# A change to a kernel

A Trainium2 kernel in Tile. Each change is traced through the code before it is run; then its result is given, and at the end why.

## The inputs

From the reference program:

~~~python
D_MODEL = 1024
BATCH = 1
SEQ = 1024
DEPTH = 1
ATT_HEADS = 8
ATT_HEAD_DIM = 64
ATT_WIDTH = ATT_HEADS * ATT_HEAD_DIM
ATT_PATTERNS = ((128, 1), (512, 4), (2048, 16))
ATT_BLOCK = 128
SSD_HEADS = 8
SSD_HEAD_DIM = 64
SSD_WIDTH = SSD_HEADS * SSD_HEAD_DIM
SSD_GROUPS = 2
SSD_STATE = 128
SSD_CHUNK = 128
SSD_CONV_CH = SSD_WIDTH + 2 * SSD_GROUPS * SSD_STATE
DT_MIN = 0.001
DT_MAX = 0.1
LRU_WIDTH = 512
LRU_BLOCKS = 8
LRU_BLOCK_W = LRU_WIDTH // LRU_BLOCKS
LRU_C = 8.0
CONV_WIDTH = 4
D_MIX = ATT_WIDTH + SSD_WIDTH + LRU_WIDTH
IN_COLS = 3 * ATT_WIDTH + SSD_WIDTH + SSD_CONV_CH + SSD_HEADS + 2 * LRU_WIDTH
D_FF = ((8 * D_MODEL + 3 * 256 - 1) // (3 * 256)) * 256
NORM_EPS = 1e-6
SSD_NORM_EPS = 1e-5
kernel_name = 'hybrid_dilated_attn_ssd_rglru_block'
~~~

The reference program's inputs, by name, type and shape:

~~~text
x: float32 [1, 1024, 1024]
norm_mix: float32 [1, 1024]
w_in: float32 [1, 1024, 4104]
ssd_conv_w: float32 [1, 4, 1024]
ssd_conv_b: float32 [1, 1024]
ssd_dt_bias: float32 [1, 8]
ssd_a_log: float32 [1, 8]
ssd_d: float32 [1, 8]
ssd_norm: float32 [1, 512]
lru_conv_w: float32 [1, 4, 512]
lru_conv_b: float32 [1, 512]
lru_wa: float32 [1, 8, 64, 64]
lru_ba: float32 [1, 512]
lru_wx: float32 [1, 8, 64, 64]
lru_bx: float32 [1, 512]
lru_lambda: float32 [1, 512]
w_out: float32 [1, 1536, 1024]
norm_ffn: float32 [1, 1024]
w_gate: float32 [1, 1024, 2816]
w_up: float32 [1, 1024, 2816]
w_down: float32 [1, 2816, 1024]
norm_final: float32 [1024]
~~~

## The kernel

This version passes the check below.

~~~python
from contextlib import ExitStack
import concourse.bass as bass
import concourse.tile as tile
from concourse import mybir
from concourse._compat import with_exitstack
F32 = mybir.dt.float32
F32R = mybir.dt.float32r
AF = mybir.ActivationFunctionType
ALU = mybir.AluOpType
AX = mybir.AxisListType
PSUM = bass.MemoryType.PSUM
DRAM = bass.MemoryType.DRAM
P = 128
S = 1024
H2 = 512
KD = 8
NH = 8
NFF = 22
PC = {}
_o = 0
for _n, _w in (("g_mix", 8), ("g_ffn", 8), ("g_fin", 8), ("scw", 32), ("scb", 8), ("lcw", 16), ("lcb", 4),
               ("lba", 4), ("lbx", 4), ("lam", 4), ("snorm", 4), ("dskip", 4), ("dtb", 8), ("alog", 8)):
    PC[_n] = (_o, _w)
    _o += _w
NPC = _o
@with_exitstack
def tile_hybrid_block(ctx: ExitStack, tc: tile.TileContext, xT, w_in, w_dt, w_out, w_gu, w_dn, lru_g, prm,
                      c_ident, c_tri, c_sel, c_last, c_alibi, outT, probe=None, stop=None):
    nc = tc.nc
    V, A, G, T = nc.vector, nc.scalar, nc.gpsimd, nc.tensor
    dma = nc.sync.dma_start
    const = ctx.enter_context(tc.tile_pool(name="const", bufs=1))
    hp = ctx.enter_context(tc.tile_pool(name="hp", bufs=16))
    ep = ctx.enter_context(tc.tile_pool(name="ep", bufs=4))
    wp = ctx.enter_context(tc.tile_pool(name="wp", bufs=2))
    sm = ctx.enter_context(tc.tile_pool(name="sm", bufs=2))
    dr = ctx.enter_context(tc.tile_pool(name="dr", bufs=1, space=DRAM))
    psm = ctx.enter_context(tc.tile_pool(name="psm", bufs=2, space=PSUM))
    pctx = ExitStack()
    ps2 = pctx.enter_context(tc.tile_pool(name="ps2", bufs=2, space=PSUM))
    ps1 = pctx.enter_context(tc.tile_pool(name="ps1", bufs=2, space=PSUM))
    def slot(pool, tag, dt=F32, bufs=None):
        return pool.tile([P, S], dt, name=tag, tag=tag, bufs=bufs)
    def ev():
        return slot(ep, "e")
    def f(ap):
        return ap.bitcast(F32)
    def sub(eng, out, a, b):
        eng.tensor_tensor(out=out, in0=a, in1=b, op=ALU.subtract)
    def mul(eng, out, a, b):
        eng.tensor_tensor(out=out, in0=a, in1=b, op=ALU.mult)
    def add(eng, out, a, b):
        eng.tensor_tensor(out=out, in0=a, in1=b, op=ALU.add)
    def act(out, in_, func, **kw):
        A.activation(out=out, in_=in_, func=func, **kw)
    def split(src, hi, lo, le=None):
        act(hi, src, AF.Copy)
        sub(le or V, lo, src, f(hi))
    wcount = [0]
    def wload(src, n=S):
        st = wp.tile([P, S], F32, name="wst", tag="wst", bufs=2)
        dma(out=st[:, :n], in_=src)
        hi = wp.tile([P, S], F32R, name="whi", tag="whi")
        lo = wp.tile([P, S], F32R, name="wlo", tag="wlo")
        wcount[0] += 1
        split(st[:, :n], hi[:, :n], lo[:, :n], G if wcount[0] % 3 == 0 else V)
        return hi, lo
    def proj_unit(ps, whi, wlo, ahi, alo, nk, half, first=True, last=True):
        sl = slice(half * H2, half * H2 + H2)
        n, tot = 0, 3 * nk
        for k in range(nk):
            ws = slice(k * P, k * P + P)
            for w, a in ((whi, ahi[k]), (whi, alo[k]), (wlo, ahi[k])):
                T.matmul(ps, lhsT=w[:, ws], rhs=a[:, sl], start=(first and n == 0), stop=(last and n == tot - 1))
                n += 1
    pr = const.tile([P, NPC], F32, name="pr")
    def pc(name, i=0, n=1, rows=slice(0, P)):
        o, w = PC[name]
        return pr[rows, o + i:o + i + n]
    ident = const.tile([P, P], F32, name="ident")
    tri = const.tile([P, P], F32, name="tri")
    elast = const.tile([P, P], F32, name="elast")
    ones = const.tile([P, P], F32, name="ones")
    rB = const.tile([P, S], F32, name="rB", tag="rB")
    V.memset(ones, 1.0)
    def rsqrt_small(out, sums, n, eps):
        w = out.shape[-1]
        v = sm.tile([P, 8], F32, name="rv", tag="rv")[:, :w]
        y = sm.tile([P, 8], F32, name="ry", tag="ry")[:, :w]
        V.tensor_scalar(out=v, in0=sums, scalar1=1.0 / n, scalar2=eps, op0=ALU.mult, op1=ALU.add)
        act(y, v, AF.Sqrt)
        V.reciprocal(out=out, in_=y)
        mul(V, y, out, out)
        mul(V, y, y, v)
        V.tensor_scalar(out=y, in0=y, scalar1=-0.5, scalar2=1.5, op0=ALU.mult, op1=ALU.add)
        mul(V, out, out, y)
    def rnorm(sums, out, n, eps, ps1, ps2):
        pn = ps1.tile([P, 8], F32, name="p1", tag="p1")
        for tb in range(8):
            T.matmul(pn[:, tb:tb + 1], lhsT=sums[:, tb * P:tb * P + P], rhs=ones[:, 0:1], start=True, stop=True)
        rn = sm.tile([P, 8], F32, name="rn", tag="rn")
        rsqrt_small(rn, pn, n, eps)
        pb = ps2.tile([P, S], F32, name="p2", tag="p2")
        for tb in range(8):
            rb = sm.tile([P, P], F32, name="rb", tag="rb")
            V.tensor_scalar(out=rb, in0=ones, scalar1=rn[:, tb:tb + 1], scalar2=None, op0=ALU.mult)
            T.matmul(pb[:, tb * P:tb * P + P], lhsT=rb, rhs=ident, start=True, stop=True)
        V.tensor_copy(out, pb)
    dma(out=pr, in_=prm)
    hhi, hlo = [], []
    with tc.tile_pool(name="np", bufs=2) as npool:
        ssum = [slot(npool, "ssum"), slot(npool, "ssum")]
        for k in range(KD):
            xt = slot(npool, "xt", bufs=4)
            dma(out=xt, in_=xT[k * P:k * P + P, :])
            if k == 0:
                dma(out=ident, in_=c_ident)
            hi, lo = slot(hp, "h", F32R), slot(hp, "h", F32R)
            act(hi, xt, AF.Copy, scale=pc("g_mix", k))
            V.scalar_tensor_tensor(out=lo, in0=xt, scalar=pc("g_mix", k), in1=f(hi), op0=ALU.mult, op1=ALU.subtract)
            hhi.append(hi)
            hlo.append(lo)
            if k < 2:
                act(ssum[k], xt, AF.Square)
            else:
                sq = slot(npool, "sq")
                act(sq, xt, AF.Square)
                add((V, G)[k % 2], ssum[k % 2], ssum[k % 2], sq)
        add(V, ssum[0], ssum[0], ssum[1])
        rnorm(ssum[0], rB, 1024.0, 1e-6, ps1, ps2)
    if probe:
        probe("rB", rB)
    dma(out=tri, in_=c_tri)
    dma(out=elast, in_=c_last)
    def in_proj(chunk, dst):
        whi, wlo = wload(w_in[chunk])
        for hf in range(2):
            ps = psm.tile([P, H2], F32, name="mm", tag="mm")
            proj_unit(ps, whi, wlo, hhi, hlo, KD, hf)
            sl = slice(hf * H2, hf * H2 + H2)
            mul(V, dst[:, sl], ps, rB[:, sl])
    def softplus_small(dst, x, shape, neg=False):
        t = [sm.tile(shape, F32, name=f"sp{i}", tag=f"sp{i}", bufs=1) for i in range(5)]
        y, d, w, w2, q = t
        act(y, x, AF.Abs)
        act(y, y, AF.Exp, scale=-1.0)
        V.tensor_scalar(out=d, in0=y, scalar1=2.0, scalar2=None, op0=ALU.add)
        V.reciprocal(out=d, in_=d)
        mul(V, w, y, d)
        mul(V, w2, w, w)
        V.tensor_scalar(out=q, in0=w2, scalar1=2.0 / 17.0, scalar2=2.0 / 15.0, op0=ALU.mult, op1=ALU.add)
        for c in (13.0, 11.0, 9.0, 7.0, 5.0, 3.0, 1.0):
            mul(V, q, q, w2)
            V.tensor_scalar(out=q, in0=q, scalar1=2.0 / c, scalar2=None, op0=ALU.add)
        mul(V, q, q, w)
        V.tensor_scalar(out=d, in0=x, scalar1=(-1.0 if neg else 1.0), scalar2=0.0, op0=ALU.mult, op1=ALU.max)
        add(V, dst, d, q)
    def conv(y, x, wname, bname, c):
        act(y, x, AF.Identity, scale=pc(wname, 4 * c + 3), bias=pc(bname, c))
        for k in range(3):
            d = 3 - k
            V.scalar_tensor_tensor(out=y[:, d:], in0=x[:, :S - d], scalar=pc(wname, 4 * c + k), in1=y[:, d:],
                                   op0=ALU.mult, op1=ALU.add)
    yspill = dr.tile([4, P, S], F32, name="yspill")
    qkv = dr.tile([12, P, S], F32, name="qkv")
    ssd_ctx = ExitStack()
    sp = ssd_ctx.enter_context(tc.tile_pool(name="sp", bufs=1))
    xs = sp.tile([P, 4, S], F32, name="xs")
    bct = sp.tile([P, 4, S], F32, name="bct")
    sel = sp.tile([40, NH * P], F32R, name="sel")
    acT = sp.tile([40, S], F32R, name="acT")
    selst = ev()
    dma(out=selst[:40, :], in_=c_sel)
    act(sel, selst[:40, :], AF.Copy)
    clam = const.tile([P, 4], F32, name="clam")
    softplus_small(clam, pc("lam", 0, 4), [P, 4], neg=True)
    V.tensor_scalar(out=clam, in0=clam, scalar1=-8.0, scalar2=None, op0=ALU.mult)
    with tc.tile_pool(name="lp", bufs=1) as lp:
        gst = ev()
        V.memset(gst, 0.0)
        gv = gst.rearrange("p (m c x) -> p m c x", m=2, c=4)
        for b in range(2):
            dma(out=gv[64 * b:64 * b + 64, :, :, 64 * b:64 * b + 64],
                in_=lru_g.rearrange("m (c b) k x -> b k m c x", b=2)[b])
        ghi, glo = slot(lp, "ghi", F32R), slot(lp, "glo", F32R)
        split(gst, ghi, glo)
        for c in range(4):
            xp = ev()
            in_proj(28 + c, xp)
            g = slot(lp, "g")
            in_proj(24 + c, g)
            xc = slot(lp, "xc", bufs=2)
            conv(xc, xp, "lcw", "lcb", c)
            xh, xl = slot(lp, "xh", F32R), slot(lp, "xl", F32R)
            split(xc, xh, xl)
            ri = []
            for m, bname in ((0, "lba"), (1, "lbx")):
                t = slot(lp, "ri", bufs=2)
                pg = ps2.tile([P, S], F32, name="p2", tag="p2")
                ws = slice((4 * m + c) * P, (4 * m + c) * P + P)
                for hf in range(2):
                    sl = slice(hf * H2, hf * H2 + H2)
                    for n, (w, a) in enumerate(((ghi, xh), (ghi, xl), (glo, xh))):
                        T.matmul(pg[:, sl], lhsT=w[:, ws], rhs=a[:, sl], start=(n == 0), stop=(n == 2))
                act(t, pg, AF.Sigmoid, bias=pc(bname, c))
                ri.append(t)
            r, i = ri
            a, a2 = slot(lp, "la"), slot(lp, "la2")
            act(a, r, AF.Exp, scale=clam[:, c:c + 1])
            act(r, r, AF.Tanh, scale=clam[:, c:c + 1])
            mul(G, i, i, xc)
            act(a2, a, AF.Square)
            V.scalar_tensor_tensor(out=a2, in0=a2, scalar=1.0, in1=r, op0=ALU.add, op1=ALU.mult)
            act(a2, a2, AF.Sqrt, scale=-1.0)
            mul(V, i, a2, i)
            V.tensor_tensor_scan(out=a2, data0=a, data1=i, initial=0.0, op0=ALU.mult, op1=ALU.add)
            act(g, g, AF.Gelu_apprx_tanh)
            mul(V, g, a2, g)
            dma(out=yspill[c], in_=g)
            if probe:
                probe(f"lru{c}", g)
    wd = ev()
    dma(out=wd[:, :64], in_=w_dt)
    wdt = const.tile([P, KD, 40], F32R, name="wdt")
    V.memset(f(wdt), 0.0)
    wdv = wd[:, :64].rearrange("p (k c) -> p k c", c=8)
    act(wdt[:, :, 0:8], wdv, AF.Copy)
    sub(V, wdt[:, :, 32:40], wdv, f(wdt[:, :, 0:8]))
    dtr = ev()[0:8, :]
    pd = ps2.tile([P, S], F32, name="p2", tag="p2")
    for hf in range(2):
        sl = slice(hf * H2, hf * H2 + H2)
        for k in range(KD):
            T.matmul(pd[0:40, sl], lhsT=wdt[:, k, :], rhs=hhi[k][:, sl], start=(k == 0), stop=(k == KD - 1))
            if k < KD - 1:
                T.matmul(pd[0:8, sl], lhsT=wdt[:, k + 1, 0:8], rhs=hlo[k + 1][:, sl], start=False, stop=False)
            if k == 0:
                T.matmul(pd[0:8, sl], lhsT=wdt[:, 0, 0:8], rhs=hlo[0][:, sl], start=False, stop=False)
    act(dtr, pd[32:40, :], AF.Copy)
    add(V, dtr, pd[0:8, :], dtr)
    mul(V, dtr, dtr, rB[0:8, :])
    pt = ps1.tile([P, 64], F32, name="p1", tag="p1")
    for c in range(8):
        T.transpose(pt[:, 8 * c:8 * c + 8], dtr[:, c * P:c * P + P], ident[0:8, 0:8])
    dt = const.tile([P, 8, NH], F32, name="dt")
    add(V, dt, pt.rearrange("p (c h) -> p c h", h=8), pc("dtb", 0, 8).unsqueeze(1).broadcast_to([P, 8, NH]))
    dtf = dt.rearrange("p c h -> p (c h)")
    softplus_small(dtf, dtf, [P, 64])
    ab = const.tile([P, 8], F32, name="ab")
    act(ab, pc("alog", 0, 8), AF.Exp)
    V.tensor_scalar(out=ab, in0=ab, scalar1=-1.0, scalar2=None, op0=ALU.mult)
    da = const.tile([P, 8, NH], F32, name="da")
    mul(V, da, dt, ab.unsqueeze(1).broadcast_to([P, 8, NH]))
    pa = ps1.tile([P, 64], F32, name="p1", tag="p1")
    T.matmul(pa, lhsT=tri, rhs=da.rearrange("p c h -> p (c h)"), start=True, stop=True)
    acs = const.tile([P, 8, NH], F32, name="acs")
    V.tensor_copy(acs.rearrange("p c h -> p (c h)"), pa)
    pl = ps1.tile([P, 64], F32, name="p1", tag="p1")
    T.matmul(pl, lhsT=elast, rhs=acs.rearrange("p c h -> p (c h)"), start=True, stop=True)
    dec = const.tile([P, 8, NH], F32, name="dec")
    cdec = const.tile([P, 8, NH], F32, name="cdec")
    act(cdec.rearrange("p c h -> p (c h)"), pl, AF.Exp)
    sub(V, dec, pl.rearrange("p (c h) -> p c h", h=8), acs)
    act(dec, dec, AF.Exp)
    pat = ps2.tile([P, S], F32, name="p2", tag="p2")
    for c in range(8):
        T.transpose(pat[0:8, c * P:c * P + P], acs[:, c, :], ident)
    V.memset(f(acT), 0.0)
    act(acT[0:8, :], pat[0:8, :], AF.Copy)
    sub(V, acT[32:40, :], pat[0:8, :], f(acT[0:8, :]))
    if probe:
        probe("dt", dt)
        probe("acs", acs)
    for c in (4, 5, 6, 7, 0, 1, 2, 3):
        xp = ev()
        in_proj(16 + c, xp)
        y = bct[:, c - 4, :] if c >= 4 else xs[:, c, :]
        conv(y, xp, "scw", "scb", c)
        act(y, y, AF.Silu)
    pctx.close()
    dsk = pc("dskip", 0, 4)
    wctx = ExitStack()
    wk = wctx.enter_context(tc.tile_pool(name="wk", bufs=2))
    psw = wctx.enter_context(tc.tile_pool(name="psw", bufs=1, space=PSUM))
    prevf, prevs = [None, None], [None, None]
    def ssd_front(c, g):
        cs = slice(c * P, c * P + P)
        hs = slice(4 * g, 4 * g + 4)
        bc = wk.tile([P, 2, 2, P], F32R, name="bc", tag="bc")
        split(bct[:, g::2, cs], bc[:, 0], bc[:, 1], G)
        pA = psw.tile([P, 512], F32, name="pA", tag="pA", bufs=2)
        for p in range(2):
            T.transpose(pA[:, p * P:p * P + P], xs[:, 2 * g + p, cs], ident)
        T.transpose(pA[:, 256:384], bct[:, g, cs], ident)
        for n, (w, a) in enumerate(((0, 0), (0, 1), (1, 0))):
            T.matmul(pA[:, 384:512], lhsT=bc[:, w, 0, :], rhs=bc[:, a, 1, :], start=(n == 0), stop=(n == 2))
        xd = wk.tile([P, 2, 4, 64], F32, name="xd", tag="xd")
        mul(V, xd[:, 0], pA[:, 0:256].rearrange("p (h d) -> p h d", h=4),
            dt[:, c, hs].unsqueeze(2).broadcast_to([P, 4, 64]))
        xds = wk.tile([P, 2, 4, 64], F32R, name="xds", tag="xds")
        split(xd[:, 0], xds[:, 0], xds[:, 1])
        gm = wk.tile([P, P], F32, name="gm", tag="gm")
        mul(V, gm, pA[:, 384:512], tri)
        xg = xs[:, 2 * g:2 * g + 2, cs]
        mul(G, xg, xg, dsk[:, 2 * g:2 * g + 2].unsqueeze(2).broadcast_to([P, 2, P]))
        prev = prevs[g]
        if c < 7:
            bt = wk.tile([P, 2, P], F32R, name="bt", tag="bt")
            split(pA[:, 256:384], bt[:, 0], bt[:, 1])
            mul(G, xd[:, 1], xd[:, 0], dec[:, c, hs].unsqueeze(2).broadcast_to([P, 4, 64]))
            xws = wk.tile([P, 2, 256], F32R, name="xws", tag="xws")
            split(xd[:, 1].rearrange("p h d -> p (h d)"), xws[:, 0], xws[:, 1], G)
            pS = psw.tile([P, 256], F32, name="pS", tag="pS")
            for n, (w, a) in enumerate(((0, 0), (0, 1), (1, 0))):
                T.matmul(pS, lhsT=bt[:, w], rhs=xws[:, a], start=(n == 0), stop=(n == 2))
            nf = wk.tile([P, 4, 64], F32, name="nf", tag="nf", bufs=4)
            psv = pS.rearrange("p (h d) -> p h d", h=4)
            if c > 0:
                mul(G, nf, prevf[g], cdec[:, c, hs].unsqueeze(2).broadcast_to([P, 4, 64]))
                add(V, nf, psv, nf)
            else:
                V.tensor_copy(nf, psv)
            prevf[g] = nf
            prevs[g] = wk.tile([P, 2, 256], F32R, name="prevs", tag="prevs", bufs=4)
            split(nf.rearrange("p h d -> p (h d)"), prevs[g][:, 0], prevs[g][:, 1], G)
        return bc, xds, gm, prev
    def ssd_back(c, g, bc, xds, gm, prev):
        cs = slice(c * P, c * P + P)
        pB = psw.tile([P, 4, P], F32, name="pB", tag="pB")
        for e in range(4):
            h = 4 * g + e
            T.matmul(pB[:, e, :], lhsT=sel[:, h * P:h * P + P], rhs=acT[:, cs], start=True, stop=True)
        mt = wk.tile([P, 4, P], F32, name="mt", tag="mt")
        for e in range(4):
            V.tensor_scalar(out=mt[:, e, :], in0=pB[:, e, :], scalar1=acs[:, c, 4 * g + e:4 * g + e + 1],
                            scalar2=0.0, op0=ALU.subtract, op1=ALU.min)
        xg = xs[:, 2 * g:2 * g + 2, cs]
        if c > 0:
            yx = wk.tile([P, 2, 2, P], F32, name="yx", tag="yx")
            for e in range(2):
                es = slice(64 * e, 64 * e + 64)
                act(yx[es, 1], pB[es].rearrange("p (a e) i -> p a e i", e=2)[:, :, e, :], AF.Exp)
            pO = psw.tile([P, 2, P], F32, name="pO", tag="pO")
            for p in range(2):
                ws = slice(p * P, p * P + P)
                for n, (w, a) in enumerate(((0, 0), (0, 1), (1, 0))):
                    T.matmul(pO[:, p, :], lhsT=prev[:, w, ws], rhs=bc[:, a, 1, :], start=(n == 0), stop=(n == 2))
            mul(V, yx[:, 0], pO, yx[:, 1])
            add(G, xg, xg, yx[:, 0])
        act(mt, mt, AF.Exp)
        mul(V, mt, mt, gm.unsqueeze(1).broadcast_to([P, 4, P]))
        mh = wk.tile([P, 4, P], F32R, name="mh", tag="mh")
        ml = wk.tile([P, 4, P], F32R, name="ml", tag="ml")
        split(mt, mh, ml)
        pY = psw.tile([64, 4, P], F32, name="pY", tag="pY")
        for e in range(4):
            for n, (w, a) in enumerate(((0, mh), (0, ml), (1, mh))):
                T.matmul(pY[:, e, :], lhsT=xds[:, w, e, :], rhs=a[:, e, :], start=(n == 0), stop=(n == 2))
        for e in range(2):
            es = slice(64 * e, 64 * e + 64)
            add(V, xg[es], pY.rearrange("p (a e) i -> p a e i", e=2)[:, :, e, :], xg[es])
    units = [(c, g) for c in range(8) for g in range(2)]
    fr = ssd_front(*units[0])
    for u, (c, g) in enumerate(units):
        nx = ssd_front(*units[u + 1]) if u + 1 < len(units) else None
        ssd_back(c, g, *fr)
        fr = nx
    wctx.close()
    if probe:
        for p in range(4):
            probe(f"ssdy{p}", xs[:, p, :])
    pctx = ExitStack()
    ps2 = pctx.enter_context(tc.tile_pool(name="ps2b", bufs=2, space=PSUM))
    ps1 = pctx.enter_context(tc.tile_pool(name="ps1b", bufs=2, space=PSUM))
    def qkv_chunk(j):
        t = ev()
        in_proj(j, t)
        if j < 8:
            dma(out=qkv[j], in_=t)
            return
        vt = ev()
        for hf in range(2):
            pv = ps1.tile([P, H2], F32, name="p1", tag="p1")
            for tb in range(4):
                o = (4 * hf + tb) * P
                T.transpose(pv[:, tb * P:tb * P + P], t[:, o:o + P], ident)
            act(vt[:, hf * H2:hf * H2 + H2], pv, AF.Copy)
        dma(out=qkv[j], in_=vt)
    for p in range(4):
        for j in (p, 4 + p, 8 + p):
            qkv_chunk(j)
    for g in range(2):
        ssq = []
        for p in (2 * g, 2 * g + 1):
            z = ev()
            in_proj(12 + p, z)
            act(z, z, AF.Silu)
            mul(G, xs[:, p, :], xs[:, p, :], z)
            act(z, xs[:, p, :], AF.Square)
            ssq.append(z)
        add(G, ssq[0], ssq[0], ssq[1])
        rg = ev()
        rnorm(ssq[0], rg, 256.0, 1e-5, ps1, ps2)
        for p in (2 * g, 2 * g + 1):
            V.scalar_tensor_tensor(out=xs[:, p, :], in0=xs[:, p, :], scalar=pc("snorm", p), in1=rg,
                                   op0=ALU.mult, op1=ALU.mult)
            if probe:
                probe(f"ssd{p}", xs[:, p, :])
    def to_y(src):
        hi, lo = slot(hp, "h", F32R), slot(hp, "h", F32R)
        split(src, hi, lo)
        return hi, lo
    yssd = [to_y(xs[:, p, :]) for p in range(4)]
    ssd_ctx.close()
    pctx.close()
    x1 = []
    for n in range(8):
        t = slot(hp, "h")
        dma(out=t, in_=xT[n * P:n * P + P, :])
        x1.append(t)
    def out_proj(m, ys, done=None):
        for nn in range(4):
            whi, wlo = wload(w_out[m, nn])
            for n in (2 * nn, 2 * nn + 1):
                o = (n % 2) * H2
                for hf in range(2):
                    ps = psm.tile([P, H2], F32, name="mm", tag="mm")
                    proj_unit(ps, whi[:, o:o + H2], wlo[:, o:o + H2], [y[0] for y in ys], [y[1] for y in ys], 4, hf)
                    sl = slice(hf * H2, hf * H2 + H2)
                    add(V, x1[n][:, sl], ps, x1[n][:, sl])
                if done:
                    done(n)
    at_ctx = ExitStack()
    ap_ = at_ctx.enter_context(tc.tile_pool(name="ap", bufs=1))
    psa = at_ctx.enter_context(tc.tile_pool(name="psa", bufs=1, space=PSUM))
    att = ap_.tile([P, 4, S], F32, name="att")
    yatt = []
    vs = [None] * 4
    def load_v(p):
        vst = slot(ap_, "ld", bufs=4)
        dma(out=vst, in_=qkv[8 + p])
        vs[p] = []
        for j in range(4):
            t = ap_.tile([P, 2, 2, P], F32R, name="vs", tag="vs", bufs=6)
            vv = vst[:, j * 256:j * 256 + 256].rearrange("p (t h d) -> p t h d", t=2, h=2)
            act(t[:, :, :, 0:64], vv, AF.Copy)
            sub(G, t[:, :, :, 64:128], vv, f(t[:, :, :, 0:64]))
            vs[p].append(t)
    def load_qk(h):
        p, es = h // 2, slice(64 * (h % 2), 64 * (h % 2) + 64)
        q, k = slot(ap_, "ld", bufs=4), slot(ap_, "ld", bufs=4)
        for t, j in ((q, p), (k, 4 + p)):
            dma(out=t[0:64, :], in_=qkv[j, es, :])
            dma(out=t[64:128, :], in_=qkv[j, es, :])
        qs, ks, kl = (slot(ap_, "qkl", F32R, bufs=4) for _ in range(3))
        act(qs, q, AF.Copy, scale=0.125)
        act(ks, k, AF.Copy)
        V.scalar_tensor_tensor(out=qs[64:128, :], in0=q[64:128, :], scalar=0.125, in1=f(qs[64:128, :]),
                               op0=ALU.mult, op1=ALU.subtract)
        sub(V, kl[0:64, :], k[0:64, :], f(ks[0:64, :]))
        tab = slot(ap_, "ld", bufs=4)
        dma(out=tab, in_=c_alibi[h])
        return qs, ks, kl, tab
    def att_scores(h, qq, qs, ks, kl, tab):
        pes = []
        for qi in range(2):
            qb = 2 * qq + qi
            nk = (qb + 1) * P
            qc = slice(qb * P, qb * P + P)
            pe = slot(ap_, "pe", bufs=4)
            mx = sm.tile([P, 5], F32, name="mx", tag="mx", bufs=6)
            last = None
            for k0 in range(0, nk, H2):
                kc = slice(k0, min(nk, k0 + H2))
                w = kc.stop - k0
                sc = psa.tile([P, H2], F32, name="sc", tag="sc", bufs=3)
                T.matmul(sc[:, :w], lhsT=qs[:, qc], rhs=ks[:, kc], start=True, stop=False)
                T.matmul(sc[:, :w], lhsT=qs[0:64, qc], rhs=kl[0:64, kc], start=False, stop=True)
                o = S - nk
                m = mx[:, 0:1] if k0 == 0 else mx[:, 4:5]
                V.tensor_tensor_reduce(out=pe[:, kc], in0=sc[:, :w], in1=tab[:, o + k0:o + kc.stop], scale=1.0,
                                       scalar=(-3.0e38 if k0 == 0 else last), op0=ALU.add, op1=ALU.max, accum_out=m)
                last = m
            V.tensor_scalar(out=mx[:, 1:2], in0=last, scalar1=-1.0, scalar2=None, op0=ALU.mult)
            act(pe[:, :nk], pe[:, :nk], AF.Exp, bias=mx[:, 1:2], accum_out=mx[:, 2:3])
            V.reciprocal(out=mx[:, 3:4], in_=mx[:, 2:3])
            mul(G, pe[:, :nk], pe[:, :nk], mx[:, 3:4].broadcast_to([P, nk]))
            pes.append(pe)
        return pes
    def att_values(h, qq, pes):
        p, hh = h // 2, h % 2
        es = slice(64 * hh, 64 * hh + 64)
        po = psa.tile([P, 256], F32, name="po", tag="po")
        nkb = 2 * qq + 2
        for k2 in range(qq + 1):
            pt = psa.tile([P, 2, 256], F32, name="pt", tag="pt", bufs=2)
            for j in range(2):
                kb = 2 * k2 + j
                for qi in range(2):
                    if kb <= 2 * qq + qi:
                        T.transpose(pt[:, j, qi * P:qi * P + P], pes[qi][:, kb * P:kb * P + P], ident)
            pth = ap_.tile([P, 2, 256], F32R, name="pth", tag="pth", bufs=4)
            ptl = ap_.tile([P, 2, 256], F32R, name="ptl", tag="ptl", bufs=4)
            if k2 < qq:
                split(pt, pth, ptl)
            else:
                split(pt[:, 0, :], pth[:, 0, :], ptl[:, 0, :])
                split(pt[:, 1, P:], pth[:, 1, P:], ptl[:, 1, P:])
            for j in range(2):
                kb = 2 * k2 + j
                q0 = P if kb == nkb - 1 else 0
                va, ph, plo = vs[p][k2][:, j, hh, :], pth[:, j, q0:], ptl[:, j, q0:]
                if kb == 0:
                    T.matmul(po, lhsT=va, rhs=ph, start=True, stop=False)
                T.matmul(po[0:64, q0:], lhsT=va[:, 0:64], rhs=plo, start=False, stop=False)
                if kb > 0:
                    T.matmul(po[:, q0:], lhsT=va, rhs=ph, start=False, stop=(kb == nkb - 1))
        ac = att[es, p, qq * 256:qq * 256 + 256]
        act(ac, po[64:128, :], AF.Copy)
        add(V, ac, po[0:64, :], ac)
    def load_lru():
        ys = []
        for c in range(4):
            t = ev()
            dma(out=t, in_=yspill[c])
            ys.append(to_y(t))
        return ys
    pend = None
    for h in range(NH):
        if h % 2 == 0:
            load_v(h // 2)
        qk = load_qk(h)
        for qq in range(4):
            pes = att_scores(h, qq, *qk)
            if pend:
                att_values(*pend)
            pend = (h, qq, pes)
        if h == 3:
            out_proj(1, yssd)
        if h == 6:
            out_proj(2, load_lru())
    att_values(*pend)
    if probe:
        for p in range(4):
            probe(f"att{p}", att[:, p, :])
    yatt = [to_y(att[:, p, :]) for p in range(4)]
    at_ctx.close()
    ps2 = ctx.enter_context(tc.tile_pool(name="ps2c", bufs=1, space=PSUM))
    ps1 = ctx.enter_context(tc.tile_pool(name="ps1c", bufs=2, space=PSUM))
    fp = ctx.enter_context(tc.tile_pool(name="fp", bufs=1))
    h2h, h2l = [None] * 8, [None] * 8
    ssum2 = slot(fp, "ssum2")
    def norm2(n):
        hi, lo = slot(fp, "h2", F32R, bufs=16), slot(fp, "h2", F32R, bufs=16)
        act(hi, x1[n], AF.Copy, scale=pc("g_ffn", n))
        V.scalar_tensor_tensor(out=lo, in0=x1[n], scalar=pc("g_ffn", n), in1=f(hi), op0=ALU.mult, op1=ALU.subtract)
        h2h[n], h2l[n] = hi, lo
        if n == 0:
            act(ssum2, x1[n], AF.Square)
        else:
            sq = ev()
            act(sq, x1[n], AF.Square)
            add(G, ssum2, ssum2, sq)
    out_proj(0, yatt, norm2)
    if probe:
        for n in range(8):
            probe(f"x1_{n}", x1[n])
    r2 = const.tile([P, S], F32, name="r2", tag="rB")
    rnorm(ssum2, r2, 1024.0, 1e-6, ps1, ps2)
    GS = 2
    for g in range(NFF // GS):
        sh, sl_ = [], []
        for j in range(GS):
            ff = g * GS + j
            ghi_, glo_ = wload(w_gu[0, ff])
            sg = ev()
            for hf in range(2):
                ps = psm.tile([P, H2], F32, name="mm", tag="mm")
                proj_unit(ps, ghi_, glo_, h2h, h2l, KD, hf)
                hs = slice(hf * H2, hf * H2 + H2)
                mul(V, sg[:, hs], ps, r2[:, hs])
            act(sg, sg, AF.Silu)
            mul(G, sg, sg, r2)
            uhi, ulo = wload(w_gu[1, ff])
            hi, lo = slot(hp, "h", F32R), slot(hp, "h", F32R)
            for hf in range(2):
                ps = psm.tile([P, H2], F32, name="mm", tag="mm")
                proj_unit(ps, uhi, ulo, h2h, h2l, KD, hf)
                hs = slice(hf * H2, hf * H2 + H2)
                mul(V, sg[:, hs], ps, sg[:, hs])
                split(sg[:, hs], hi[:, hs], lo[:, hs])
            sh.append(hi)
            sl_.append(lo)
        wds = [wload(w_dn[g * GS + j]) for j in range(GS)]
        for hf in range(2):
            hs = slice(hf * H2, hf * H2 + H2)
            for n in range(8):
                ps = psm.tile([P, H2], F32, name="mm", tag="mm")
                for j in range(GS):
                    ws = slice(n * P, n * P + P)
                    for m, (w, a) in enumerate(((wds[j][0], sh[j]), (wds[j][0], sl_[j]), (wds[j][1], sh[j]))):
                        T.matmul(ps, lhsT=w[:, ws], rhs=a[:, hs], start=(j == 0 and m == 0),
                                 stop=(j == GS - 1 and m == 2))
                add(V, x1[n][:, hs], ps, x1[n][:, hs])
    if probe:
        for n in range(8):
            probe(f"x2_{n}", x1[n])
    for hf in range(2):
        hs = slice(hf * H2, hf * H2 + H2)
        sq0 = ssum2[:, hs]
        act(sq0, x1[0][:, hs], AF.Square)
        for n in range(1, 8):
            sq = ev()[:, :H2]
            act(sq, x1[n][:, hs], AF.Square)
            add(V, sq0, sq0, sq)
        pn = ps1.tile([P, 4], F32, name="p1", tag="p1")
        for tb in range(4):
            T.matmul(pn[:, tb:tb + 1], lhsT=sq0[:, tb * P:tb * P + P], rhs=ones[:, 0:1], start=True, stop=True)
        rn = sm.tile([P, 8], F32, name="rn", tag="rn")
        rsqrt_small(rn[:, :4], pn, 1024.0, 1e-6)
        pb = ps1.tile([P, H2], F32, name="p1", tag="p1")
        for tb in range(4):
            rb = sm.tile([P, P], F32, name="rb", tag="rb")
            V.tensor_scalar(out=rb, in0=ones, scalar1=rn[:, tb:tb + 1], scalar2=None, op0=ALU.mult)
            T.matmul(pb[:, tb * P:tb * P + P], lhsT=rb, rhs=ident, start=True, stop=True)
        for n in range(8):
            V.scalar_tensor_tensor(out=x1[n][:, hs], in0=x1[n][:, hs], scalar=pc("g_fin", n), in1=pb,
                                   op0=ALU.mult, op1=ALU.mult)
            dma(out=outT[n * P:n * P + P, hs], in_=x1[n][:, hs])
def _constants():
    import numpy as np
    ident = np.eye(P, dtype=np.float32)
    tri = np.triu(np.ones((P, P), np.float32))
    last = np.zeros((P, P), np.float32)
    last[P - 1, :] = 1.0
    sel = np.zeros((40, NH, P), np.float32)
    for h in range(NH):
        sel[h, h, :] = 1.0
        sel[32 + h, h, :] = 1.0
    d = np.arange(P)[:, None] + 7 * P - np.arange(S)[None, :]
    mult = ((d >= 0) & (d <= 128)).astype(np.int64) + ((d >= 0) & (d % 4 == 0) & (d <= 512)) \
        + ((d >= 0) & (d % 16 == 0) & (d <= 2048))
    ln = np.log(np.maximum(mult, 1).astype(np.float64))
    slopes = 2.0 ** (-8.0 * np.arange(1, NH + 1) / NH)
    alibi = np.where(mult[None] > 0, -slopes[:, None, None] * d[None] + ln[None], -1.0e30).astype(np.float32)
    return {"c_ident": ident, "c_tri": tri, "c_sel": sel.reshape(40, NH * P), "c_last": last, "c_alibi": alibi}
def _lay_out(i):
    import numpy as np
    a = {k: np.asarray(v) for k, v in i.items()}
    w_in = a["w_in"][0]
    cols = np.concatenate([np.arange(0, 3072), np.arange(3080, 4104)])
    w_main = w_in[:, cols].reshape(KD, P, 32, P).transpose(2, 1, 0, 3).reshape(32, P, S)
    w_dt = w_in[:, 3072:3080].reshape(KD, P, 8).transpose(1, 0, 2).reshape(P, 64)
    w_out = a["w_out"][0].reshape(3, 4, P, 4, 2, P).transpose(0, 3, 2, 4, 1, 5).reshape(3, 4, P, S)
    w_gu = np.stack([a[n][0].reshape(KD, P, NFF, P).transpose(2, 1, 0, 3).reshape(NFF, P, S)
                     for n in ("w_gate", "w_up")])
    w_dn = a["w_down"][0].reshape(NFF, P, S)
    lru_g = np.stack([a["lru_wa"][0], a["lru_wx"][0]])
    prm = np.zeros((P, NPC), np.float32)
    def put(name, v):
        o, w = PC[name]
        prm[:, o:o + w] = v
    def chan(v):
        return v.reshape(-1, P).T
    put("g_mix", chan(a["norm_mix"][0]))
    put("g_ffn", chan(a["norm_ffn"][0]))
    put("g_fin", chan(a["norm_final"]))
    put("scw", a["ssd_conv_w"][0].reshape(4, 8, P).transpose(2, 1, 0).reshape(P, 32))
    put("scb", chan(a["ssd_conv_b"][0]))
    put("lcw", a["lru_conv_w"][0].reshape(4, 4, P).transpose(2, 1, 0).reshape(P, 16))
    put("lcb", chan(a["lru_conv_b"][0]))
    put("lba", chan(a["lru_ba"][0]))
    put("lbx", chan(a["lru_bx"][0]))
    put("lam", chan(a["lru_lambda"][0]))
    put("snorm", chan(a["ssd_norm"][0]))
    put("dskip", chan(np.repeat(a["ssd_d"][0], 64)))
    put("dtb", np.broadcast_to(a["ssd_dt_bias"][0], (P, 8)))
    put("alog", np.broadcast_to(a["ssd_a_log"][0], (P, 8)))
    arrays = {"xT": a["x"][0].T, "w_in": w_main, "w_dt": w_dt, "w_out": w_out, "w_gu": w_gu, "w_dn": w_dn,
              "lru_g": lru_g, "prm": prm}
    arrays.update(_constants())
    return {k: np.ascontiguousarray(v) for k, v in arrays.items()}
def kernel(**inputs):
    import numpy as np
    import concourse.bacc as bacc
    from concourse.bass_utils import run_bass_kernel_spmd
    arrays = _lay_out(inputs)
    nc = bacc.Bacc("TRN2", target_bir_lowering=False, num_devices=1)
    args = [nc.dram_tensor(k, v.shape, mybir.dt.from_np(v.dtype), kind="ExternalInput").ap()
            for k, v in arrays.items()]
    args.append(nc.dram_tensor("outT", (S, S), F32, kind="ExternalOutput").ap())
    with tile.TileContext(nc) as tc:
        tile_hybrid_block(tc, *args)
    r = run_bass_kernel_spmd(nc, [arrays], core_ids=[0])
    return np.ascontiguousarray(r.results[0]["outT"].T)[None]
~~~

## The check

Each version is built for the chip and then run in the instruction-level simulator with its race detector on. The run must end, and the outputs must be finite and agree with the reference within bounds. A version can fail by a data race, a semaphore race, a deadlock, NaN or inf, wrong values, a read of memory that it has not written, or a refusal by the build. The simulator fills memory that was never written with NaN and refuses most reads of bytes that still belong to an earlier tile. Tile gives a tile its slot at its first write; tiles of one tag take their slots in the order in which the code first writes them, while other ready work may be reordered; a deadlock over slots is found when the kernel is built. The race detector takes semaphore waits and drains, with what follows from them, as order. Queue order serves between TensorE's matmuls and transposes, except in the row-tile case below; on another engine it does not order a compute instruction's write after an earlier compute instruction's read, whatever the distance. It also counts as data races, when nothing orders them, two engines on one PSUM bank and 32-partition quadrant, reads included; two matmuls from different row tiles of one tiling mode into one bank and quadrant; and two Pool instructions in which different Q7 cores both read or both write the same 16 partitions, the cores being counted from each operand's start partition. A wait on an engine's compute instruction covers its earlier compute instructions. Most reads of SBUF or PSUM bytes last written under another tensor's name are refused, padding included.

## Change 1, to the kernel above

~~~diff
--- before.py
+++ after.py
@@ -56,14 +56,12 @@
     def split(src, hi, lo, le=None):
         act(hi, src, AF.Copy)
         sub(le or V, lo, src, f(hi))
-    wcount = [0]
-    def wload(src, n=S):
+    def wload(src, pool=None, le=None):
         st = wp.tile([P, S], F32, name="wst", tag="wst", bufs=2)
-        dma(out=st[:, :n], in_=src)
-        hi = wp.tile([P, S], F32R, name="whi", tag="whi")
-        lo = wp.tile([P, S], F32R, name="wlo", tag="wlo")
-        wcount[0] += 1
-        split(st[:, :n], hi[:, :n], lo[:, :n], G if wcount[0] % 3 == 0 else V)
+        dma(out=st, in_=src)
+        hi = (pool or wp).tile([P, S], F32R, name="whi", tag="whi", bufs=2)
+        lo = (pool or wp).tile([P, S], F32R, name="wlo", tag="wlo", bufs=2)
+        split(st, hi, lo, le or V)
         return hi, lo
     def proj_unit(ps, whi, wlo, ahi, alo, nk, half, first=True, last=True):
         sl = slice(half * H2, half * H2 + H2)
@@ -83,6 +81,7 @@
     ones = const.tile([P, P], F32, name="ones")
     rB = const.tile([P, S], F32, name="rB", tag="rB")
     V.memset(ones, 1.0)
+    eps = const.tile([P, 1], F32, name="eps")
     def rsqrt_small(out, sums, n, eps):
         w = out.shape[-1]
         v = sm.tile([P, 8], F32, name="rv", tag="rv")[:, :w]
@@ -107,6 +106,7 @@
             T.matmul(pb[:, tb * P:tb * P + P], lhsT=rb, rhs=ident, start=True, stop=True)
         V.tensor_copy(out, pb)
     dma(out=pr, in_=prm)
+    act(eps, ones[:, 0:1], AF.Sqrt)
     hhi, hlo = [], []
     with tc.tile_pool(name="np", bufs=2) as npool:
         ssum = [slot(npool, "ssum"), slot(npool, "ssum")]
@@ -114,9 +114,10 @@
             xt = slot(npool, "xt", bufs=4)
             dma(out=xt, in_=xT[k * P:k * P + P, :])
             if k == 0:
+                w0 = wload(w_in[28])
                 dma(out=ident, in_=c_ident)
             hi, lo = slot(hp, "h", F32R), slot(hp, "h", F32R)
-            act(hi, xt, AF.Copy, scale=pc("g_mix", k))
+            V.tensor_scalar(out=hi, in0=xt, scalar1=pc("g_mix", k), scalar2=None, op0=ALU.mult)
             V.scalar_tensor_tensor(out=lo, in0=xt, scalar=pc("g_mix", k), in1=f(hi), op0=ALU.mult, op1=ALU.subtract)
             hhi.append(hi)
             hlo.append(lo)
@@ -130,10 +131,13 @@
         rnorm(ssum[0], rB, 1024.0, 1e-6, ps1, ps2)
     if probe:
         probe("rB", rB)
-    dma(out=tri, in_=c_tri)
-    dma(out=elast, in_=c_last)
-    def in_proj(chunk, dst):
-        whi, wlo = wload(w_in[chunk])
+    def in_proj(chunk, dst, w=None, ps=None, le=None):
+        whi, wlo = w or wload(w_in[chunk], le=le)
+        if ps is not None:
+            for hf in range(2):
+                proj_unit(ps[:, hf * H2:hf * H2 + H2], whi, wlo, hhi, hlo, KD, hf)
+            mul(V, dst, ps, rB)
+            return
         for hf in range(2):
             ps = psm.tile([P, H2], F32, name="mm", tag="mm")
             proj_unit(ps, whi, wlo, hhi, hlo, KD, hf)
@@ -169,15 +173,15 @@
     bct = sp.tile([P, 4, S], F32, name="bct")
     sel = sp.tile([40, NH * P], F32R, name="sel")
     acT = sp.tile([40, S], F32R, name="acT")
-    selst = ev()
-    dma(out=selst[:40, :], in_=c_sel)
-    act(sel, selst[:40, :], AF.Copy)
     clam = const.tile([P, 4], F32, name="clam")
     softplus_small(clam, pc("lam", 0, 4), [P, 4], neg=True)
     V.tensor_scalar(out=clam, in0=clam, scalar1=-8.0, scalar2=None, op0=ALU.mult)
     with tc.tile_pool(name="lp", bufs=1) as lp:
+        xp0, g0 = ev(), slot(lp, "g", bufs=2)
+        in_proj(28, xp0, w=w0, ps=ps2.tile([P, S], F32, name="p2", tag="p2"))
+        in_proj(24, g0, ps=ps2.tile([P, S], F32, name="p2", tag="p2"))
         gst = ev()
-        V.memset(gst, 0.0)
+        G.memset(gst, 0.0)
         gv = gst.rearrange("p (m c x) -> p m c x", m=2, c=4)
         for b in range(2):
             dma(out=gv[64 * b:64 * b + 64, :, :, 64 * b:64 * b + 64],
@@ -185,10 +189,12 @@
         ghi, glo = slot(lp, "ghi", F32R), slot(lp, "glo", F32R)
         split(gst, ghi, glo)
         for c in range(4):
-            xp = ev()
-            in_proj(28 + c, xp)
-            g = slot(lp, "g")
-            in_proj(24 + c, g)
+            if c == 0:
+                xp, g = xp0, g0
+            else:
+                xp, g = ev(), slot(lp, "g", bufs=2)
+                in_proj(28 + c, xp)
+                in_proj(24 + c, g)
             xc = slot(lp, "xc", bufs=2)
             conv(xc, xp, "lcw", "lcb", c)
             xh, xl = slot(lp, "xh", F32R), slot(lp, "xl", F32R)
@@ -219,6 +225,11 @@
             dma(out=yspill[c], in_=g)
             if probe:
                 probe(f"lru{c}", g)
+    dma(out=tri, in_=c_tri)
+    dma(out=elast, in_=c_last)
+    selst = ev()
+    dma(out=selst[:40, :], in_=c_sel)
+    act(sel, selst[:40, :], AF.Copy)
     wd = ev()
     dma(out=wd[:, :64], in_=w_dt)
     wdt = const.tile([P, KD, 40], F32R, name="wdt")
@@ -386,9 +397,11 @@
                 T.transpose(pv[:, tb * P:tb * P + P], t[:, o:o + P], ident)
             act(vt[:, hf * H2:hf * H2 + H2], pv, AF.Copy)
         dma(out=qkv[j], in_=vt)
-    for p in range(4):
+    def qkv_pair(p):
         for j in (p, 4 + p, 8 + p):
             qkv_chunk(j)
+    qkv_pair(0)
+    qkv_pair(1)
     for g in range(2):
         ssq = []
         for p in (2 * g, 2 * g + 1):
@@ -399,7 +412,7 @@
             act(z, xs[:, p, :], AF.Square)
             ssq.append(z)
         add(G, ssq[0], ssq[0], ssq[1])
-        rg = ev()
+        rg = slot(sp, "rg")
         rnorm(ssq[0], rg, 256.0, 1e-5, ps1, ps2)
         for p in (2 * g, 2 * g + 1):
             V.scalar_tensor_tensor(out=xs[:, p, :], in0=xs[:, p, :], scalar=pc("snorm", p), in1=rg,
@@ -411,6 +424,8 @@
         split(src, hi, lo)
         return hi, lo
     yssd = [to_y(xs[:, p, :]) for p in range(4)]
+    qkv_pair(2)
+    qkv_pair(3)
     ssd_ctx.close()
     pctx.close()
     x1 = []
@@ -420,7 +435,7 @@
         x1.append(t)
     def out_proj(m, ys, done=None):
         for nn in range(4):
-            whi, wlo = wload(w_out[m, nn])
+            whi, wlo = wload(w_out[m, nn], le=G)
             for n in (2 * nn, 2 * nn + 1):
                 o = (n % 2) * H2
                 for hf in range(2):
@@ -453,11 +468,10 @@
             dma(out=t[0:64, :], in_=qkv[j, es, :])
             dma(out=t[64:128, :], in_=qkv[j, es, :])
         qs, ks, kl = (slot(ap_, "qkl", F32R, bufs=4) for _ in range(3))
-        act(qs, q, AF.Copy, scale=0.125)
+        act(qs, q, AF.Copy)
         act(ks, k, AF.Copy)
-        V.scalar_tensor_tensor(out=qs[64:128, :], in0=q[64:128, :], scalar=0.125, in1=f(qs[64:128, :]),
-                               op0=ALU.mult, op1=ALU.subtract)
-        sub(V, kl[0:64, :], k[0:64, :], f(ks[0:64, :]))
+        sub(G, qs[64:128, :], q[64:128, :], f(qs[64:128, :]))
+        sub(G, kl[0:64, :], k[0:64, :], f(ks[0:64, :]))
         tab = slot(ap_, "ld", bufs=4)
         dma(out=tab, in_=c_alibi[h])
         return qs, ks, kl, tab
@@ -478,7 +492,7 @@
                 T.matmul(sc[:, :w], lhsT=qs[0:64, qc], rhs=kl[0:64, kc], start=False, stop=True)
                 o = S - nk
                 m = mx[:, 0:1] if k0 == 0 else mx[:, 4:5]
-                V.tensor_tensor_reduce(out=pe[:, kc], in0=sc[:, :w], in1=tab[:, o + k0:o + kc.stop], scale=1.0,
+                V.tensor_tensor_reduce(out=pe[:, kc], in0=sc[:, :w], in1=tab[:, o + k0:o + kc.stop], scale=0.125,
                                        scalar=(-3.0e38 if k0 == 0 else last), op0=ALU.add, op1=ALU.max, accum_out=m)
                 last = m
             V.tensor_scalar(out=mx[:, 1:2], in0=last, scalar1=-1.0, scalar2=None, op0=ALU.mult)
@@ -567,66 +581,73 @@
             probe(f"x1_{n}", x1[n])
     r2 = const.tile([P, S], F32, name="r2", tag="rB")
     rnorm(ssum2, r2, 1024.0, 1e-6, ps1, ps2)
-    GS = 2
-    for g in range(NFF // GS):
-        sh, sl_ = [], []
-        for j in range(GS):
-            ff = g * GS + j
-            ghi_, glo_ = wload(w_gu[0, ff])
-            sg = ev()
-            for hf in range(2):
-                ps = psm.tile([P, H2], F32, name="mm", tag="mm")
-                proj_unit(ps, ghi_, glo_, h2h, h2l, KD, hf)
-                hs = slice(hf * H2, hf * H2 + H2)
-                mul(V, sg[:, hs], ps, r2[:, hs])
-            act(sg, sg, AF.Silu)
-            mul(G, sg, sg, r2)
-            uhi, ulo = wload(w_gu[1, ff])
-            hi, lo = slot(hp, "h", F32R), slot(hp, "h", F32R)
-            for hf in range(2):
-                ps = psm.tile([P, H2], F32, name="mm", tag="mm")
-                proj_unit(ps, uhi, ulo, h2h, h2l, KD, hf)
-                hs = slice(hf * H2, hf * H2 + H2)
-                mul(V, sg[:, hs], ps, sg[:, hs])
-                split(sg[:, hs], hi[:, hs], lo[:, hs])
-            sh.append(hi)
-            sl_.append(lo)
-        wds = [wload(w_dn[g * GS + j]) for j in range(GS)]
+    psd = ctx.enter_context(tc.tile_pool(name="psd", bufs=2, space=PSUM))
+    def gate_up(ff):
+        ghi_, glo_ = wload(w_gu[0, ff])
+        sg = ev()
         for hf in range(2):
+            ps = psm.tile([P, H2], F32, name="mm", tag="mm")
+            proj_unit(ps, ghi_, glo_, h2h, h2l, KD, hf)
             hs = slice(hf * H2, hf * H2 + H2)
+            mul(V, sg[:, hs], ps, r2[:, hs])
+        act(sg, sg, AF.Silu)
+        mul(G, sg, sg, r2)
+        uhi, ulo = wload(w_gu[1, ff])
+        hi, lo = slot(hp, "h", F32R), slot(hp, "h", F32R)
+        for hf in range(2):
+            ps = psm.tile([P, H2], F32, name="mm", tag="mm")
+            proj_unit(ps, uhi, ulo, h2h, h2l, KD, hf)
+            hs = slice(hf * H2, hf * H2 + H2)
+            mul(V, sg[:, hs], ps, sg[:, hs])
+            split(sg[:, hs], hi[:, hs], lo[:, hs])
+        return hi, lo
+    def down(ffs, ss, halves=((0, H2), (H2, H2))):
+        wds = [wload(w_dn[ff], pool=fp, le=G) for ff in ffs]
+        for o, w in halves:
+            hs = slice(o, o + w)
             for n in range(8):
-                ps = psm.tile([P, H2], F32, name="mm", tag="mm")
-                for j in range(GS):
-                    ws = slice(n * P, n * P + P)
-                    for m, (w, a) in enumerate(((wds[j][0], sh[j]), (wds[j][0], sl_[j]), (wds[j][1], sh[j]))):
-                        T.matmul(ps, lhsT=w[:, ws], rhs=a[:, hs], start=(j == 0 and m == 0),
-                                 stop=(j == GS - 1 and m == 2))
+                ws = slice(n * P, n * P + P)
+                ps = psd.tile([P, H2], F32, name="dn", tag="dn")[:, :w]
+                for j in range(len(ffs)):
+                    for m, (wt, a) in enumerate(((wds[j][0], ss[j][0]), (wds[j][0], ss[j][1]), (wds[j][1], ss[j][0]))):
+                        T.matmul(ps, lhsT=wt[:, ws], rhs=a[:, hs], start=(j == 0 and m == 0),
+                                 stop=(j == len(ffs) - 1 and m == 2))
                 add(V, x1[n][:, hs], ps, x1[n][:, hs])
-    if probe:
-        for n in range(8):
-            probe(f"x2_{n}", x1[n])
-    for hf in range(2):
-        hs = slice(hf * H2, hf * H2 + H2)
+            if len(halves) > 2:
+                final(o, w)
+    def final(o, w):
+        hs = slice(o, o + w)
         sq0 = ssum2[:, hs]
         act(sq0, x1[0][:, hs], AF.Square)
         for n in range(1, 8):
-            sq = ev()[:, :H2]
+            sq = ev()[:, :w]
             act(sq, x1[n][:, hs], AF.Square)
             add(V, sq0, sq0, sq)
+        nb = w // P
         pn = ps1.tile([P, 4], F32, name="p1", tag="p1")
-        for tb in range(4):
+        for tb in range(nb):
             T.matmul(pn[:, tb:tb + 1], lhsT=sq0[:, tb * P:tb * P + P], rhs=ones[:, 0:1], start=True, stop=True)
         rn = sm.tile([P, 8], F32, name="rn", tag="rn")
-        rsqrt_small(rn[:, :4], pn, 1024.0, 1e-6)
+        rsqrt_small(rn[:, :nb], pn[:, :nb], 1024.0, 1e-6)
         pb = ps1.tile([P, H2], F32, name="p1", tag="p1")
-        for tb in range(4):
+        for tb in range(nb):
             rb = sm.tile([P, P], F32, name="rb", tag="rb")
             V.tensor_scalar(out=rb, in0=ones, scalar1=rn[:, tb:tb + 1], scalar2=None, op0=ALU.mult)
             T.matmul(pb[:, tb * P:tb * P + P], lhsT=rb, rhs=ident, start=True, stop=True)
         for n in range(8):
-            V.scalar_tensor_tensor(out=x1[n][:, hs], in0=x1[n][:, hs], scalar=pc("g_fin", n), in1=pb,
+            V.scalar_tensor_tensor(out=x1[n][:, hs], in0=x1[n][:, hs], scalar=pc("g_fin", n), in1=pb[:, :w],
                                    op0=ALU.mult, op1=ALU.mult)
             dma(out=outT[n * P:n * P + P, hs], in_=x1[n][:, hs])
+    GS = 2
+    pend = None
+    for g in range(NFF // GS):
+        ss = []
+        for j in range(GS):
+            ss.append(gate_up(g * GS + j))
+            if j == 0 and pend:
+                down(*pend)
+        pend = (range(g * GS, g * GS + GS), ss)
+    down(*pend, halves=((0, H2), (H2, 256), (H2 + 256, 256)))
 def _constants():
     import numpy as np
     ident = np.eye(P, dtype=np.float32)
@@ -642,7 +663,7 @@
         + ((d >= 0) & (d % 16 == 0) & (d <= 2048))
     ln = np.log(np.maximum(mult, 1).astype(np.float64))
     slopes = 2.0 ** (-8.0 * np.arange(1, NH + 1) / NH)
-    alibi = np.where(mult[None] > 0, -slopes[:, None, None] * d[None] + ln[None], -1.0e30).astype(np.float32)
+    alibi = np.where(mult[None] > 0, 8.0 * (-slopes[:, None, None] * d[None] + ln[None]), -1.0e30).astype(np.float32)
     return {"c_ident": ident, "c_tri": tri, "c_sel": sel.reshape(40, NH * P), "c_last": last, "c_alibi": alibi}
 def _lay_out(i):
     import numpy as np
~~~

### Trace

1. The diff, in order.
- `wload`: loses `n` and the Pool rotation; gains `pool` and `le`.
- New const tile `eps`; `act(eps, ones[:, 0:1], AF.Sqrt)`.
- `w0 = wload(w_in[28])` comes early; `hi` is now made by `V.tensor_scalar`.
- `in_proj` takes `w`, `ps` and `le`, and can use a two-bank "p2" tile.
- Loads of `tri`, `elast`, `sel` move after the LRU; chunks 28 and 24 are projected first; tag "g" gets 2 buffers; `G.memset(gst)`.
- `qkv_pair(2)` and `(3)` move after `yssd`; `rg` moves to `sp`.
- `out_proj` weights split on Pool.
- `load_qk`: no 0.125; two half-height subtractions on Pool. Scale 0.125 in the reduce, table times 8.
- The FFN becomes `gate_up`/`down`/`final`, with a new PSUM pool `psd` and fp tags "whi"/"wlo".

2. SBUF, in bytes. hp 65536, ep 16384, wp 24576: 106496. const: pr 480, four 512-byte tiles 2048, rB 4096, eps 32, clam 32, wdt 1280, five 256-byte tiles 1280, ab 32: 9280. sm: rv/ry/rn 192, rb 1024, sp0–4 1280, mx 192: 2688. LRU phase: sp is 16384+16384+4096+4096+4096 = 45056, and lp is 12 slots, 49152. The sum is 212672 against about 208 KiB. The attention phase has ap = 16384+16384+12288+16384+16384+8192+8192 = 94208, also totalling 212672; it grows only by the 32 bytes of `eps`. FFN: fp 4096+65536+16384 = 86016, total 204480. All three fit, two of them narrowly.

3. PSUM. First phase: psm 2, ps2 4, ps1 2, so 8 banks. FFN: psm 2, ps2c 2, ps1c 2, psd 2, so 8. Each `proj_unit` half is 512 columns, one bank. The budget closes exactly.

4. Early weights. `w0` takes the first whi/wlo slots and chunk 24 the second; no other `wload` lies between, and chunk 28 is consumed first. In "p2", rnorm's `pb` is first-written before the two projection tiles, whose `mul(V, dst, ps, rB)` waits for `V.tensor_copy(out, pb)`. No cycle forms. `mul` has one PSUM input, which is legal.

5. Moved constants. `tri` is first read by the matmul into `pa`, `elast` by `pl`, `sel` in `ssd_back`; all follow the moved loads. `gst` is cleared on Pool before its DMAs, an overlap that Tile tracks. `g0` and `xp0` are written before c = 0 reads them.

6. Could `yssd` before `qkv_pair(2)` deadlock? All 16 "h" slots hold hhi/hlo, and the later pairs still read these. The first `act` of `to_y` must therefore wait for those matmuls. The pairs themselves need weights, "mm", "e" and "p1", none held by `yssd`: its source is `xs`, and `rg` no longer sits in "e". No later "h" write precedes them either. Other ready work may be scheduled past the blocked write, so the wait ends once pair 3 has read hhi/hlo.

7. Attention values. Previously 0.125·q·k + tab; now (q·k + 8·tab)·0.125, with the scale applied to the combined value before the max. The mask becomes −1.25e29, still finite. `last` is already scaled and is used as the initial maximum of the next block, consistently. Rows 64:128 of `qs` hold q minus its rounded half, so `qs`·`ks` plus the `kl` term still gives the split product.

8. FFN. "h": x1 takes 8, leaving 8. Trip g = 0 uses 4. At g = 1, gate_up(2) makes 6, `down` of (0, 1) frees 4 once done, and gate_up(3) adds 2. Middle and last trips are the same; the last `down` runs after gate_up(21). `down` needs two whi and two wlo in fp, exactly 2 buffers each. In the last call, halves are 0:512, 512:768, 768:1024. `final` reads only columns already added, `nb` is 4, 2, 2, and `pb[:, :w]` is wholly written. The inner loop uses `wt`, so `w` survives.

9. Half-height operands on Pool: `sub(G, qs[64:128, :], q[64:128, :], f(qs[64:128, :]))`. This code was on VectorE. The operands are SBUF and elementwise, so the operation is legal there. But counted from start partition 64, core 0 serves 64–79, core 1 80–95, core 2 96–111 and core 3 112–127. Every other Pool instruction that touches these partitions is full height, with cores 4–7 on them.

10. Does anything order it against its Pool neighbours? At h = 0 the neighbour before is the last `sub(G, t[:, :, :, 64:128], vv, ...)` of `load_v`, in which core 4 reads and writes 64–79. The `qs` subtraction waits for the DMAs into `q` and for `act(qs, q, AF.Copy)`. That ACT instruction reads `q` into a fresh "qkl" slot; `vst`, `q`, `k` and `tab` are the four fresh "ld" slots. None of these waits for the `vs` subtraction to complete. Queue order does not help: the Trainium skill's GPSIMD page states that a core starts its share of the next instruction while other cores may still be busy with the previous one. Unless a wait stands between the two, core 0 can thus write 64–79 while core 4 still does.

11. Must they share bytes? `t` and `qs` are different tiles, so there is no ordinary overlap. The check, however, names two Pool instructions whose different cores both read or both write the same 16 partitions, listing read with read, and states this by partitions rather than bytes. Under that wording the pair qualifies. If the detector requires the same bytes, slot reuse for `q` and `qs` passes through DMA and ACT writes with waits, and the pair is clean. At odd heads the neighbour is `mul(G, pe...)`, with the same exposure.

12. The reverse side: `kl[0:64]` uses cores 0–3 on partitions 0–63, the usual cores. The next `mul(G, pe...)` follows scores that read `qs`, so a chain through TensorE and VectorE orders it.

13. Weighing: space, slots, values and written bytes close; step 6 is the tightest slot wait and resolves. What stands is the offset Pool subtraction of step 9, likely unordered against the full-height one before it from the first head on. A data race is the forecast, with doubt only over whether the rule needs shared bytes.

Verdict before the run: it fails with a data race (chance of passing: 36 in 100).

### Result

The version passed the check.

## Why change 1 passed

A near version deadlocked:

~~~text
DeadlockException: Deadlock detected!
Tile whi_7278 (needed by I-7280, InstActivation from kernel.py::55) is waiting for a slot of tag 'whi' (without tag= or offset=, a tile's tag is its name) of pool 'fp' (bufs=1); all of that tag's slots are held by whi_7272.
Tile dn_7298 (needed by I-7299, InstMatmult from kernel.py::613) is waiting for a slot of tag 'dn' (without tag= or offset=, a tile's tag is its name) of pool 'psd' (bufs=2); all of that tag's slots are held by dn_7282, dn_7290.
[cut]
~~~

From that version to this one:

~~~diff
--- before.py
+++ after.py
@@ -60,6 +60,6 @@
         st = wp.tile([P, S], F32, name="wst", tag="wst", bufs=2)
         dma(out=st, in_=src)
-        hi = (pool or wp).tile([P, S], F32R, name="whi", tag="whi")
-        lo = (pool or wp).tile([P, S], F32R, name="wlo", tag="wlo")
+        hi = (pool or wp).tile([P, S], F32R, name="whi", tag="whi", bufs=2)
+        lo = (pool or wp).tile([P, S], F32R, name="wlo", tag="wlo", bufs=2)
         split(st, hi, lo, le or V)
         return hi, lo
~~~

The tightest new place is `down`. The line `wds = [wload(w_dn[ff], pool=fp, le=G) for ff in ffs]` takes two weight pairs from `fp`, a pool opened with `bufs=1`, and both pairs must live together. Each "dn" group runs j = 0 and then j = 1 into one tile, and all eight values of n read both pairs.

`bufs=2` on "whi" and "wlo" in `wload` gives both pairs a slot. The near version left it out, so in `fp` these two tags had one slot each. Its message shows the cycle. whi_7278, likely the second weight, waits for the slot of whi_7272, likely the first. The first is released only after the matmuls of every n. The two "dn" tiles held, dn_7282 and dn_7290, cannot finish without the second weight, and dn_7298 waits for one of their slots.

The deciding rule: a tag has as many slots as its `bufs`, as the code and the message show, and a slot frees only after its tile's last use, read or write. Tile found this at build, so no program existed.

With two slots both weights are written, each group reaches j = 1, `add(V, x1[n][:, hs], ps, x1[n][:, hs])` empties it, and "dn" rotates. For its "whi" and "wlo" slots a later `down` waits for matmuls of the earlier one, which need nothing from it.

The trace in hindsight. Step 11 went wrong, resting on step 10, and step 13 made its forecast from it. Step 11 took `sub(G, qs[64:128, :], q[64:128, :], f(qs[64:128, :]))` and the earlier `sub(G, t[:, :, :, 64:128], ...)` as racing because different cores serve partitions 64–79. It had itself noted that the tiles differ. Its remark that at odd heads the neighbour is `mul(G, pe...)` does not hold at head 7: there the weight splits of `out_proj(2, load_lru())`, on Pool through `le=G`, come between in the code.

The core count from the start partition was right, and the hazard is real on trn2. The Trainium skill's GPSIMD page describes only reading what another core wrote in the preceding Pool instruction. Here `q` comes from DMA and `qs` from ACT, so the printed lines show no such dependence.

Step 10 inferred from the tile dependences that no wait stands between the two; the semaphores that Tile placed are not printed. The pass does not tell whether shared bytes are required or a wait was present; a run isolating this is not run.

Step 8 did reach the real risk, "exactly 2 buffers each", but without stating that j = 1 makes both weights live at once. The byte sums of step 2 recount correctly.

To carry over. When weight tiles move to a pool with `bufs=1`, count how many tiles of each tag one accumulation group needs alive together. Before calling a Pool instruction at an offset start partition a race, check whether a wait orders it and its Pool neighbour.
